# A change to a kernel

A Trainium2 kernel in Tile. Each change is traced through the code before it is run; then its result is given, and at the end why.

## The inputs

From the reference program:

~~~python
D_MODEL = 2048
BATCH = 1
SEQ = 256
DEPTH = 1
HEAD_DIM = 128
SB_HEADS = 8
DSA_HEADS = 8
IDX_HEADS = 16
IDX_DIM = 64
TOPK_MAX = 256
D_FF = 5632
CONV_WIDTH = 3
Q_BLOCK = 128
ROPE_THETA = 10000.0
NORM_EPS = 1e-6
N_MOD = 6
SB_WIDTH = SB_HEADS * HEAD_DIM
DSA_WIDTH = DSA_HEADS * HEAD_DIM
IDX_Q_WIDTH = IDX_HEADS * IDX_DIM
IN_SPLIT_SIZES = (SB_WIDTH, SB_WIDTH, SB_WIDTH, DSA_WIDTH, DSA_WIDTH, DSA_WIDTH,
                  IDX_Q_WIDTH, IDX_DIM, IDX_HEADS, D_MODEL, D_MODEL)
IN_WIDTH = 3 * SB_WIDTH + 3 * DSA_WIDTH + IDX_Q_WIDTH + IDX_DIM + IDX_HEADS + 2 * D_MODEL
CHUNK = 64
N_MIXERS = 4
CONV_KERNEL = 31
LN_EPS = 1e-5
RWKV_HEAD_DIM = 64
RWKV_HEADS = D_MODEL // RWKV_HEAD_DIM
DECAY_LORA = 96
AAA_LORA = 96
GATE_LORA = 256
GN_EPS = 64e-5
SHORT_KERNEL = 3
FOX_HEAD_DIM = 128
FOX_HEADS = D_MODEL // FOX_HEAD_DIM
D_FF_2 = 4 * D_MODEL
RMS_EPS = 1e-6
_drawn_inputs = setup_inputs
def setup_inputs(seed=0):
    out = dict(first_inputs(seed))
    for name, value in second_inputs(seed + 1).items():
        if name != "x":
            out[name + "_2"] = value
    return out
def setup_inputs(seed=0):
    import zlib
    import numpy as np
    out = dict(_drawn_inputs(seed))
    spreads = {}
    factors = {'g_mix': 2.698,
     'g_ffn': 3.582,
     'conv_b': 7.138,
     'norm1_g_2': 4.522,
     'norm2_g_2': 3.437,
     'cc_b_in_2': 4.357,
     'cc_ln_g_2': 4.228,
     'cc_ln_b_2': 4.84,
     'cc_b_out_2': 2.899,
     'final_g_2': 8.16,
     'cc_dw_b_2': 6.233}
    for name, (base, spread) in spreads.items():
        noise = np.random.default_rng([zlib.crc32(name.encode()), seed]).standard_normal(out[name].shape)
        drawn = base * np.exp(spread * noise) if base else spread * noise
        out[name] = jnp.asarray(drawn.astype(out[name].dtype))
    for name, factor in factors.items():
        out[name] = (out[name] * factor).astype(out[name].dtype)
    return out
~~~

## The kernel

This version passes the check below. Parts that the changes do not touch are left out, as marked.

~~~python
from collections import deque
from contextlib import ExitStack
import numpy as np
import concourse.bass as bass
import concourse.tile as tile
from concourse import mybir
from concourse._compat import with_exitstack
F32 = mybir.dt.float32
FR = mybir.dt.float32r
I32 = mybir.dt.int32
AF = mybir.ActivationFunctionType
OP = mybir.AluOpType
AX = mybir.AxisListType
P = 128
S = 256
D = 2048
KD = D // P
# ... lines 18 to 26 left out
NEG = -1.0e30
GONE = -3.0e38
EPS = 1e-6
LN_EPS = 1e-5
MAGIC = 12582912.0
_VEC = [
    ("b_ada", 6 * KD), ("g_mix", KD), ("g_ffn", KD), ("g_final", KD), ("norm1", KD), ("norm2", KD), ("final", KD),
# ... lines 34 to 44 left out
VOFF, NVEC = _offsets(_VEC)
VOFF2, NVEC2 = _offsets(_VEC2)
C_ID, C_TRI, C_ONE, C_SBM, C_DSM, C_INV = 0, 128, 256, 384, 768, 1152
# ... lines 48 to 52 left out
def _constants():
# ... lines 54 to 58 left out
    sb = np.where(i[:, None] >= i[None, :], NEG, 0.0)
    ds = np.where(i[None, :] > i[:, None], NEG, 0.0)
    for o, m in ((C_SBM, sb), (C_DSM, ds)):
# ... lines 62 to 69 left out
    c[:, C_INV + 3] = np.pi / 2
    c[:, C_INV + 4:C_INV + 6] = -0.5
    return c
# ... lines 73 to 79 stand in the diff
    nc = tc.nc
    R = 6
    LA = 2
    WORK = 8
    keep = ctx.enter_context(tc.tile_pool(name="keep", bufs=1))
    raw_p = ctx.enter_context(tc.tile_pool(name="raw", bufs=R))
    wp = ctx.enter_context(tc.tile_pool(name="wp", bufs=LA + 1))
# ... lines 87 to 89 left out
    pg = ctx.enter_context(tc.tile_pool(name="pg", bufs=4, space=bass.MemoryType.PSUM))
    pa = ctx.enter_context(tc.tile_pool(name="pa", bufs=3, space=bass.MemoryType.PSUM))
    vec = keep.tile([P, NVEC], F32, name="vec")
    con = keep.tile([P, NCON], F32, name="con")
    xres = keep.tile([P, KD, S], F32, name="xres")
    mod = keep.tile([P, 6 * KD], F32, name="mod")
    part = keep.tile([P, 2, 6 * KD], F32, name="part")
    aff = keep.tile([P, 5, KD], F32, name="aff")
    small = keep.tile([P, 16 + 2 * KD], F32, name="small")
    posn = keep.tile([P, S], F32, tag="k1", name="posn")
    trig = keep.tile([P, 4, S], F32, name="trig")
    ident = con[:, C_ID:C_ID + P]
    tri = con[:, C_TRI:C_TRI + P]
    ones = con[:, C_ONE:C_ONE + P]
    ones1 = con[:, C_ONE:C_ONE + 1]
    two = {}
    def vcol(name, j):
        if name in VOFF:
            o = VOFF[name] + j
            return vec[:, o:o + 1]
        o = VOFF2[name] + j
        return two["v"][:, o:o + 1]
    def second_vectors():
        v = keep.tile([P, 2048], F32, tag="multi", name="vec2")
        two["v"] = v
        two["pairs"] = [v[:, 1024 + i * 512:1536 + i * 512].rearrange("p (a s) -> p a s", a=2) for i in range(2)]
        two["n"] = 0
        nc.sync.dma_start(out=v[:, 0:NVEC2], in_=t["vec2"])
    def pair_tile():
        two["n"] ^= 1
        return two["pairs"][two["n"]]
    def slot(n, name):
        return sp.tile([P, 8, S], F32, tag=f"s{n}", name=name)
    def abank(name):
        return pa.tile([P, 512], F32, tag="a", name=name)
    def sbank(name):
        return pa.tile([P, 512], F32, tag="st", name=name, bufs=1)
    def tmp(name, cols=384):
        return tp.tile([P, 384], F32, tag="t", name=name, bufs=6)[:, :cols]
    def tmp2(name, cols=384):
        return tp.tile([P, 384], F32, tag="t2", name=name, bufs=5)[:, :cols]
    items = []
    epi = deque()
    bg = deque()
# ... lines 134 to 136 left out
    gseq = [0]
    def issue(u):
        name, k = u
        r = raw_p.tile([P, 1024], F32, tag="raw", name="raw")
        nc.sync.dma_start(out=r, in_=t[name][k])
        raws[u] = r
    def split_w(it):
        r = raws[it.uses]
        it.hi = wp.tile([P, 1024], FR, tag="hi", name="hi")
        it.lo = wp.tile([P, 1024], FR, tag="lo", name="lo")
        nc.scalar.activation(it.hi, r, AF.Copy)
        eng = nc.gpsimd if it.uses[0] == "cc_in" else nc.vector
        eng.tensor_tensor(it.lo, r, it.hi.bitcast(F32), op=OP.subtract)
    class Pairs:
        def __init__(self, n):
            self.t = [None] * n
        def new(self, p):
            self.t[p] = xp.tile([P, 2, 2, S], FR, tag="xs", name="xs")
            return self.t[p]
        def get(self, k, part):
            return self.t[k // 2][:, part, k % 2, :]
# ... lines 158 to 206 stand in the diff
                epi.append((seq, post))
        for gi in range(ng):
            it = Item((w, g * ng + gi), split_w, lambda it, k0=gi * kpg: mm(it, k0))
            if prep:
                it.prep = lambda k0=gi * kpg: prep(k0 // 2)
            if gi == 0:
                it.barrier, it.also = barrier, hook
# ... lines 214 to 219 stand in the diff
            r = raws[u]
            nc.vector.scalar_tensor_tensor(r, r, 1.0, two["c"][:, half * 1024:(half + 1) * 1024],
                                           op0=OP.mult, op1=OP.mult, accum_out=part[:, half, n:n + 1])
        return u, add
    def ada_sum(a, b):
        x, y = a * KD, b * KD
        nc.vector.tensor_tensor(mod[:, x:y], part[:, 0, x:y], part[:, 1, x:y], op=OP.add)
        nc.vector.tensor_tensor(mod[:, x:y], mod[:, x:y], vec[:, VOFF["b_ada"] + x:VOFF["b_ada"] + y], op=OP.add)
    def spread(cols, name):
        ps = abank(name)
        for tb in range(2):
            nc.tensor.matmul(ps[:, tb * P:(tb + 1) * P], cols[:, tb:tb + 1].to_broadcast([P, P]), ident,
                             start=True, stop=True)
        return ps[:, 0:S]
    mh = keep.tile([P, 2], F32, name="mh")
    def rstd(sums, eps, o):
        v = small[:, o:o + 2]
        nc.vector.tensor_scalar(v, sums, 1.0 / D, eps, op0=OP.mult, op1=OP.add)
        nc.gpsimd.tensor_tensor(v, v, mh, op=OP.pow)
        return v
    class Stat:
        EARLY = KD - 4
        def __init__(self, gain=None):
# ... lines 243 to 245 left out
            self.acc = [keep.tile([P, S], F32, name="sqacc", tag=("sq", "k0")[i]) for i in range(self.c)]
            if gain:
                self.rhs = small[:, 16:16 + 2 * KD].rearrange("p (k c) -> p k c", c=2)
                g = vec[:, VOFF[gain]:VOFF[gain] + KD]
                nc.gpsimd.memset(self.rhs[:, :, 0], 1.0)
                nc.gpsimd.tensor_tensor(self.rhs[:, :, 1], g, g, op=OP.mult)
        def add(self, x):
# ... lines 253 to 255 left out
            if j >= self.EARLY:
                s = tmp("sq", S)
                nc.scalar.activation(s, x, AF.Square)
                def late():
                    for tb in range(2):
                        nc.tensor.matmul(self.ps[:, tb * c:(tb + 1) * c], s[:, tb * P:(tb + 1) * P],
                                         ones1 if c == 1 else self.rhs[:, j], start=False, stop=(j == KD - 1),
                                         skip_group_check=True)
                later.append(late)
                return
            for i in range(c):
                sc = 1.0 if i == 0 else vcol(self.gain, j)
                if j == 0:
                    nc.scalar.activation(self.acc[i], x, AF.Square, scale=sc)
                else:
                    s = tmp("sq", S)
                    nc.scalar.activation(s, x, AF.Square, scale=sc)
# ... lines 273 to 275 left out
        def early(self):
            self.ps = sbank("sums")
            for i in range(self.c):
                for tb in range(2):
                    o = tb * self.c + i
                    nc.tensor.matmul(self.ps[:, o:o + 1], self.acc[i][:, tb * P:(tb + 1) * P], ones1,
                                     start=(i == 0 and tb == 0), stop=False, skip_group_check=True)
        def sums(self, i=0):
            return self.ps[:, 0:2 * self.c].rearrange("p (t c) -> p t c", c=self.c)[:, :, i]
    def rope(dst, ps, which, then=None):
        w = tmp("swp", S)
        nc.scalar.activation(w[0:64], ps[64:128], AF.Copy)
        nc.scalar.activation(w[64:128], ps[0:64], AF.Copy)
        nc.vector.tensor_tensor(dst, ps, trig[:, 2 * which], op=OP.mult)
        def rest():
            nc.vector.tensor_tensor(w, w, trig[:, 2 * which + 1], op=OP.mult)
            nc.vector.tensor_tensor(dst, dst, w, op=OP.add)
            if then:
# ... lines 294 to 316 stand in the diff
        for w in range(2):
            ang = trig[:, 2 * w]
            n, mm = trig[:, 2 * w + 1], posn
            nc.gpsimd.tensor_scalar(ang, posf, con[:, C_INV + w:C_INV + w + 1], None, op0=OP.mult)
            nc.gpsimd.tensor_scalar(n, ang, float(1.0 / _TWO_PI), MAGIC, op0=OP.mult, op1=OP.add)
            nc.gpsimd.tensor_scalar(n, n, MAGIC, None, op0=OP.subtract)
            for part in (PI1, PI2, PI3):
# ... lines 324 to 343 stand in the diff
        nc.scalar.activation(a, ang, AF.Abs)
        nc.scalar.activation(s, ang, AF.Sin)
        nc.scalar.activation(trig[:, 2 * w], a, AF.Sin, scale=-1.0, bias=con[:, C_INV + 3:C_INV + 4])
        nc.gpsimd.tensor_scalar(trig[:, 2 * w + 1], s, con[:, C_INV + 2:C_INV + 3], None, op0=OP.mult)
    stage = {}
    def piped(first, second, n):
        begun = set()
        def begin(p):
            if p < n and p not in begun:
                begun.add(p)
                first(p)
        def prep(p):
            begin(p)
            if p == 0:
                second(p)
            begin(p + 1)
            if p:
                second(p)
        return prep
    def h_prep(A, B, ready=None):
        xs = Pairs(KD // 2)
        us = {}
        def first(p):
            if ready:
                ready(p)
            d = xs.new(p)
            rb = stage["r1"]
            us[p] = [tmp("hn", S) for _ in range(2)]
            for i, u in enumerate(us[p]):
                k = 2 * p + i
                nc.vector.scalar_tensor_tensor(u, xres[:, k], A[:, k:k + 1], rb, op0=OP.mult, op1=OP.mult)
                nc.scalar.activation(d[:, 0, i], u, AF.Identity, bias=B[:, k:k + 1])
        def second(p):
            d = xs.t[p]
            for i, u in enumerate(us.pop(p)):
# ... lines 379 to 381 left out
        return xs, piped(first, second, KD // 2 if not ready else 0) if not ready else (lambda p: (first(p), second(p)))
    def g_prep(A):
        xs = Pairs(KD // 2)
        us = {}
        def first(p):
            d = xs.new(p)
            rb = stage["r1"]
            us[p] = u = pair_tile()
            for i in range(2):
                k = 2 * p + i
                nc.vector.scalar_tensor_tensor(u[:, i], xres[:, k], A(k), rb, op0=OP.mult, op1=OP.mult)
            nc.scalar.activation(d[:, 0], u, AF.Copy)
        def second(p):
            d = xs.t[p]
            nc.vector.tensor_tensor(d[:, 1], us.pop(p), d[:, 0].bitcast(F32), op=OP.subtract)
# ... lines 397 to 404 stand in the diff
        k = slice(2 * p, 2 * p + 2)
        q = [x.rearrange("p (a k) -> p a k", a=6)[:, 0:2, k] for x in (mod, part[:, 0], part[:, 1],
                                                                      vec[:, VOFF["b_ada"]:VOFF["b_ada"] + 6 * KD])]
        nc.vector.tensor_tensor(q[0], q[1], q[2], op=OP.add)
        nc.vector.tensor_tensor(q[0], q[0], q[3], op=OP.add)
        nc.vector.scalar_tensor_tensor(aff[:, 0, k], mod[:, KD + 2 * p:KD + 2 * p + 2], 1.0,
                                       vec[:, VOFF["g_mix"] + 2 * p:VOFF["g_mix"] + 2 * p + 2],
# ... lines 412 to 420 stand in the diff
        kr = tmp2("kr", S)
        kie = keep.tile([P, S], F32, tag="k0", name="kie")
        kio = keep.tile([P, S], F32, tag="k1", name="kio")
        wi = keep.tile([P, 2, NIH], F32, name="wi")
        m["kie"], m["kio"], m["wi"] = kie, kio, wi
        m["score"] = keep.tile([P, 384], F32, name="score")
        wit = tmp2("wit", S)
        nc.scalar.activation(wit[0:32], ps[32:64], AF.Copy)
        nc.gpsimd.memset(kie, 0.0)
        nc.gpsimd.memset(kio, 0.0)
        def weights():
            pt = abank("wi")
            for tb in range(2):
                nc.tensor.matmul(pt[:, tb * 32:(tb + 1) * 32], wit[0:32, tb * P:(tb + 1) * P],
                                 ident[0:32, 0:32], start=True, stop=True)
                nc.vector.tensor_scalar(wi[:, tb], pt[:, tb * 32:tb * 32 + NIH], NIH ** -0.5, None, op0=OP.mult)
            for o in (0, 64):
                nc.scalar.activation(kie[o:o + 32], kr[o:o + 32], AF.Copy)
                nc.scalar.activation(kio[o + 32:o + 64], kr[o:o + 32], AF.Copy)
            for h in range(NIH + 1):
                bg.append(lambda h=h: idx_head(h))
            bg.append(lambda: topk(0, 0, P, 0, 4))
            bg.append(lambda: topk(1, P, 384, 0, 4))
            bg.append(lambda: topk(0, 0, P, 4, 8))
            bg.append(lambda: topk(1, P, 384, 4, 8))
            bg.append(select)
        rope(kr, ps, 1, then=lambda: later.append(weights))
    def idx_head(h):
        if h > 0:
# ... lines 450 to 452 left out
            for tb, (x, y) in enumerate(((0, P), (P, 384))):
                nc.vector.scalar_tensor_tensor(sc[:, x:y], r[:, x:y], m["wi"][:, tb, h - 1:h], base[:, x:y],
# ... lines 455 to 458 left out
        q = m["qi"][:, h // 2]
        ps = abank("idx")
        nc.tensor.matmul(ps[:, 0:P], q[:, 0:P], ki[:, 0:P], start=True, stop=True)
        nc.tensor.matmul(ps[:, P:384], q[:, P:S], ki, start=True, stop=True)
        m["rl"] = r = tmp("rl")
        nc.scalar.activation(r, ps[:, 0:384], AF.Relu, scale=0.125)
    def topk(tb, a, b, r0, r1):
        sc = m["score"][:, a:b]
        for _ in range(r0, r1):
# ... lines 468 to 470 left out
    def select():
        sc = m["score"]
        u = tmp("sel")
        nc.vector.tensor_scalar(u, sc, GONE, 1.0, op0=OP.is_equal, op1=OP.subtract)
# ... lines 475 to 496 stand in the diff
            q, k = m["qb"][:, h], m["kb"][:, h]
            ps = abank("lg")
            nc.tensor.matmul(ps[:, 0:P], q[:, 0:P], k[:, 0:P], start=True, stop=True)
            nc.tensor.matmul(ps[:, P:384], q[:, P:S], k, start=True, stop=True)
            l = tmp2("l")
            nc.vector.scalar_tensor_tensor(l, ps[:, 0:384], SC, m["score"], op0=OP.mult, op1=OP.add)
            mx = tp.tile([P, 6], F32, tag="mx", name="mx", bufs=3)
            for b, (x, y) in enumerate(((0, P), (P, 384))):
                nc.vector.tensor_reduce(mx[:, b:b + 1], l[:, x:y], axis=AX.X, op=OP.max, negate=True)
                nc.scalar.activation(l[:, x:y], l[:, x:y], AF.Exp, bias=mx[:, b:b + 1],
                                     accum_out=mx[:, 2 + b:3 + b])
            nc.vector.reciprocal(mx[:, 4:6], mx[:, 2:4])
            for b, (x, y) in enumerate(((0, P), (P, 384))):
                nc.vector.tensor_scalar(l[:, x:y], l[:, x:y], mx[:, 4 + b:5 + b], None, op0=OP.mult)
            m["p", h] = l
        return f
    def dsa_b(h):
        def f():
            l = m.pop(("p", h))
            ps = abank("pt")
            for b in range(3):
                nc.tensor.transpose(ps[:, b * P:(b + 1) * P], l[:, b * P:(b + 1) * P], ident)
            w = tmp2("pT")
            nc.scalar.activation(w, ps[:, 0:384], AF.Copy)
            m["pT", h] = w
        return f
    def dsa_c(h):
        def f():
# ... lines 525 to 531 stand in the diff
            nc.tensor.matmul(ps[:, P:S], v[:, 0, c], w[:, P:2 * P], start=True, stop=False)
            nc.tensor.matmul(ps[:, P:S], v[:, 1, c], w[:, 2 * P:384], start=False, stop=True)
            nc.scalar.activation(m["yb"][:, h], ps[:, 0:S], AF.Copy)
        return f
    def sb_a(h):
        def f():
            if h == 0:
                nc.scalar.preload_act_table_set("natural_log_exp_and_others")
            q, k = m["qa"][:, h], m["ka"][:, h]
            ps = abank("z")
            nc.tensor.matmul(ps[:, 0:S], k[:, 0:P], q, start=True, stop=True)
            nc.tensor.matmul(ps[:, S:384], k[:, P:S], q[:, P:S], start=True, stop=True)
            z = tmp2("z")
            nc.vector.scalar_tensor_tensor(z, ps[:, 0:384], SC, con[:, C_SBM:C_SBM + 384],
                                           op0=OP.mult, op1=OP.add)
            e = tmp("e")
            nc.scalar.activation(e, z, AF.Abs)
            nc.scalar.activation(e, e, AF.Exp, scale=-1.0)
            nc.scalar.activation(e, e, AF.Ln, bias=1.0)
            s = tmp2("sp")
            nc.vector.scalar_tensor_tensor(s, z, 0.0, e, op0=OP.max, op1=OP.add)
            m["z", h] = z, s
        return f
    def sb_b(h):
        def f():
            z, s = m.pop(("z", h))
            ps = abank("suf")
            nc.tensor.matmul(ps[:, 0:384], tri, s, start=True, stop=False)
            nc.tensor.matmul(ps[:, P:S], ones, s[:, S:384], start=False, stop=True)
            nc.vector.tensor_tensor(z, z, ps[:, 0:384], op=OP.subtract)
            nc.scalar.activation(z, z, AF.Exp)
            m["w", h] = z
        return f
    def sb_c(h):
        def f():
# ... lines 567 to 573 stand in the diff
            nc.tensor.matmul(ps[:, P:S], v[:, 1, c], w[:, S:384], start=False, stop=True)
            nc.scalar.activation(m["ya"][:, h], ps[:, 0:S], AF.Copy)
        return f
    def need(name):
        while name not in m:
            bg.popleft()()
    def chain(a, b, c, name):
        for i in range(H + 2):
            if i < H:
                bg.append(a(i))
            if 0 <= i - 1 < H:
                bg.append(b(i - 1))
            if 0 <= i - 2 < H:
                bg.append(c(i - 2))
        bg.append(lambda: m.setdefault(name, True))
# ... lines 589 to 595 stand in the diff
    def sigmoid(name, i):
        def f():
            g = m[f"{name}{i // 2}"][:, 4 * (i % 2):4 * (i % 2) + 4]
            nc.scalar.activation(g, g, AF.Sigmoid)
        return f
    def merge_a(j):
# ... lines 602 to 608 stand in the diff
        def f(outs):
            d = m[f"mg{j // 8}"][:, j % 8]
            u = tmp("mb", S)
            nc.vector.tensor_tensor(u, outs[j % 4], m[f"gb{j // 8}"][:, j % 8], op=OP.mult)
            later.append(lambda: nc.vector.tensor_tensor(d, d, u, op=OP.add))
        return f
    def y_prep(xs, name):
        def prep(p):
            split_x(xs.new(p), m[name][:, 2 * p:2 * p + 2])
        return prep
    def res_epi(j, gain):
        def f(outs):
            nc.vector.scalar_tensor_tensor(xres[:, j], outs[j % 4], gain(j), xres[:, j],
                                           op0=OP.mult, op1=OP.add)
            later.append(lambda st=stage["stats"]: st.add(xres[:, j]))
        return f
    def drain_bg():
        while bg:
            bg.popleft()()
    def new_stats(gain=None):
        stage["stats"] = Stat(gain)
    def fill_ada(first):
        left = deque((n, h) for n in range(2 * KD, 6 * KD) for h in range(2))
        total = len(left)
        span = len(items) - first - 36
        for i in range(first + 2, len(items)):
            while left and (total - len(left)) * span < (i - first - 2) * total:
                items[i].extra.append(ada(*left.popleft()))
# ... lines 637 to 672 stand in the diff
                 [gate_epi(f"{gn}{j // 8}", gslots[gn, j // 8], j) for j in range(4 * i, 4 * i + 4)])
    xs_a, xs_b = Pairs(4), Pairs(4)
    for i in range(4):
        js = range(4 * i, 4 * i + 4)
        at = len(items)
        gemm("w_a", i, H, xs_a, [merge_a(j) for j in js], prep=y_prep(xs_a, "ya") if i == 0 else None,
             barrier=drain_bg if i == 0 else None)
        gemm("w_b", i, H, xs_b, [merge_b(j) for j in js], prep=y_prep(xs_b, "yb") if i == 0 else None)
        items[at + 1].also = sigmoid("ga", i)
        items[at + 3].also = sigmoid("gb", i)
# ... lines 683 to 689 left out
    for i in range(4):
        gemm("w_o", i, KD, xs_o, [res_epi(j, lambda j: aff[:, 1, j:j + 1]) for j in range(4 * i, 4 * i + 4)],
             prep=o_prep if i == 0 else None, hook=o_start if i == 0 else None)
    fill_ada(n0)
    def norm2():
        second_vectors()
        ada_sum(3, 6)
        v = rstd(stage["stats"].sums(), EPS, 0)
        stage["r1"] = spread(v, "rb")
        nc.vector.scalar_tensor_tensor(aff[:, 2], mod[:, 4 * KD:5 * KD], 1.0,
                                       vec[:, VOFF["g_ffn"]:VOFF["g_ffn"] + KD], op0=OP.add, op1=OP.mult)
        nc.vector.tensor_scalar(aff[:, 3], mod[:, 5 * KD:6 * KD], 1.0, None, op0=OP.add)
        m["f"] = [slot(n, "f") for n in (1, 2, 3, 5, 0, 4)]
    def conv3(ps, j, then):
        u = tmp2("cv", S)
        w = [vcol("conv_w", i * 2 * KF + j) for i in range(3)]
        nc.scalar.activation(u, ps, AF.Identity, scale=w[2], bias=vcol("conv_b", j))
# ... lines 707 to 713 left out
    def up_a(g, i):
        def f(outs):
            j = 2 * g + i
            def act():
                s = m["si", j] = tmp("si", S)
                nc.scalar.activation(s, a, AF.Silu)
            a = conv3(outs[i], j, act)
        return f
    def up_b(g, i):
        def f(outs):
            j = 2 * g + i
            b = conv3(outs[2 + i], KF + j, lambda: nc.vector.tensor_tensor(
                m["f"][j // 8][:, j % 8], m.pop(("si", j)), b, op=OP.mult))
        return f
    xs_u, prep_u = h_prep(aff[:, 2], mod[:, 3 * KD:4 * KD])
    for g in range(KF // 2):
        gemm("w_up", g, KD, xs_u, [up_a(g, 0), up_b(g, 0), up_a(g, 1), up_b(g, 1)],
             prep=prep_u if g == 0 else None, barrier=norm2 if g == 0 else None)
    for i in range(4):
# ... lines 733 to 735 left out
        gemm("w_down", i, KF, xs_d, [res_epi(j, lambda j: aff[:, 3, j:j + 1]) for j in range(4 * i, 4 * i + 4)],
             prep=d_prep, hook=(lambda: new_stats("g_final")) if i == 0 else None)
    def norm3():
        st = stage["stats"]
# ... lines 740 to 778 left out
        def f(outs):
            j = 2 * g + i
            s = tmp("sg", S)
            nc.scalar.activation(s, outs[2 + i], AF.Sigmoid, bias=vcol("b_in", KD + j))
            u = tp.tile([P, PAD + S], F32, tag="gu", name="gu", bufs=5)
            nc.gpsimd.memset(u[:, 0:PAD], 0.0)
            m["gu", j] = u
            def rest():
                nc.vector.scalar_tensor_tensor(u[:, PAD:], outs[i], vcol("b_in", j), s, op0=OP.add, op1=OP.mult)
                if i == 1:
                    dconv(g)
            later.append(rest)
# ... lines 791 to 834 left out
    def tap(j, acc, q, bias, last, first=False, dst=None):
        u, w = m["gu", j], vcol("dw", q * KD + j)
        def f():
            a = acc()
            out = a if not last else (cu(j) if dst is None else dst())
            if bias:
                nc.vector.tensor_scalar(out, u[:, q:q + S], w, vcol("dw_b", j), op0=OP.mult, op1=OP.add)
            elif first:
                nc.vector.tensor_scalar(out, u[:, q:q + S], w, None, op0=OP.mult)
            else:
                nc.vector.scalar_tensor_tensor(out, u[:, q:q + S], w, a, op0=OP.mult, op1=OP.add)
# ... lines 846 to 848 left out
        for tb in range(2):
# ... lines 850 to 862 left out
    def middle():
        mu = small[:, 8:10]
        nc.vector.tensor_scalar(mu, m["ln"][:, 4:6], 1.0 / (HALF * P), None, op0=OP.mult)
        def go():
            sb = spread(mu, "mid")
# ... lines 868 to 885 left out
    for g in range(KD // 2):
        gemm("cc_in", g, KD, xs_c, [glu(g, 0), glu(g, 1)],
             prep=prep_c if g == 0 else None, barrier=norm3 if g == 0 else None)
# ... lines 889 to 912 left out
        nc.vector.tensor_tensor(u, u, wide(stage["r1"]), op=OP.mult)
# ... lines 914 to 918 left out
        def f(outs):
            nc.vector.scalar_tensor_tensor(xres[:, j], outs[j % 4], vcol("b_out", j), xres[:, j],
                                           op0=OP.add, op1=OP.add)
            later.append(lambda st=stage["stats"]: st.add(xres[:, j]))
        return f
    for i in range(4):
        gemm("cc_out", i, KD, xs_s, [out_epi(j) for j in range(4 * i, 4 * i + 4)],
             prep=s_prep if i == 0 else None, barrier=ln if i == 0 else None)
# ... lines 927 to 932 left out
        def f(outs):
            r = tmp("rr", S)
            nc.scalar.activation(r, outs[j % 4], AF.Relu)
            later.append(lambda: nc.vector.tensor_tensor(m["hid"][j // 8][:, j % 8], r, outs[j % 4], op=OP.mult))
        return f
    for g in range(KM // 4):
        gemm("w1", g, KD, xs_m, [sq_epi(j) for j in range(4 * g, 4 * g + 4)],
             prep=prep_m if g == 0 else None, barrier=norm4 if g == 0 else None)
    def last_epi(j):
        def f(outs):
            nc.vector.tensor_tensor(xres[:, j], outs[j % 4], xres[:, j], op=OP.add)
            later.append(lambda st=stage["stats"]: st.add(xres[:, j]))
        return f
    for i in range(4):
# ... lines 947 to 949 left out
        gemm("w2", i, KM, xs_w, [last_epi(j) for j in range(4 * i, 4 * i + 4)], prep=w_prep,
             hook=new_stats if i == 0 else None)
    uses, left = [], {}
    for it in items:
        for u in ([it.uses] if it.uses else []) + [u for u, _ in it.extra]:
# ... lines 955 to 958 left out
    order = {u: k for k, u in enumerate(uses)}
    flow = {"issued": R, "done": set()}
    def used(u):
        left[u] -= 1
        if left[u]:
            return
        raws.pop(u)
        flow["done"].add(order[u])
        while flow["issued"] < len(uses) and flow["issued"] - R in flow["done"]:
            issue(uses[flow["issued"]])
            flow["issued"] += 1
    def run_later():
        now = later[:]
        later.clear()
        for f in now:
            f()
    def flush():
        while epi or later:
            run_later()
            if epi:
                epi.popleft()[1]()
    with tc.manual_schedule():
        start()
        n = len(items)
        nsplit = nprep = 0
        for i, it in enumerate(items):
            if it.barrier:
                flush()
# ... lines 987 to 1003 stand in the diff
            if it.also:
                it.also()
            k = 0
            while epi and (k == 0 or len(epi) > 4):
                epi.popleft()[1]()
                k += 1
            if bg and (k == 0 or i % 2):
                bg.popleft()()
            for _ in range(min(len(work), WORK)):
# ... lines 1013 to 1018 stand in the diff
        for g in range(4):
            o = sp.tile([P, 4, S], F32, tag=f"s{g}", name="o")
            for i in range(4):
                j = 4 * g + i
                nc.vector.scalar_tensor_tensor(o[:, i], xres[:, j], vcol("final", j), rb, op0=OP.mult, op1=OP.mult)
# ... lines 1024 to 1034 left out
def _layout(inp):
    w_in = inp["w_in"][0]
    o = np.cumsum([0, 1024, 1024, 1024, 1024, 1024, 1024, 1024, 64, 16, 2048, 2048])
    q_a, k_a, v_a, q_b, k_b, v_b, qi, ki, wi, g_a, g_b = (w_in[:, o[i]:o[i + 1]] for i in range(11))
    qi = qi.reshape(D, 8, 2, 2, 32).transpose(0, 1, 3, 2, 4).reshape(D, 1024)
    a = {"w_in": _retile(np.concatenate([qi, q_b, k_b, v_b, q_a, k_a, v_a, g_a, g_b], axis=1))}
# ... lines 1041 to 1045 left out
    ada = inp["w_ada"][0].reshape(2, 1024, 6 * KD, P)
    a["w_ada"] = np.ascontiguousarray(ada.transpose(2, 0, 3, 1)).reshape(12 * KD, P, 1024)
# ... lines 1048 to 1090 left out
~~~

## The check

Each version is built for the chip and then run in the instruction-level simulator with its race detector on. The run must end, and the outputs must be finite and agree with the reference within bounds. A version can fail by a data race, a semaphore race, a deadlock, NaN or inf, wrong values, a read of memory that it has not written, or a refusal by the build. The simulator fills memory that was never written with NaN and refuses most reads of bytes that still belong to an earlier tile. Tile gives a tile its slot at its first write; tiles of one tag take their slots in the order in which the code first writes them, while other ready work may be reordered; a deadlock over slots is found when the kernel is built.

## Change 1, to the kernel above

~~~diff
--- before.py
+++ after.py
@@ -73,7 +73,7 @@
 class Item:
     def __init__(self, uses, split=None, mm=None):
         self.uses, self.split, self.mm = uses, split, mm
-        self.prep = self.post = self.barrier = self.also = None
+        self.prep = self.post = self.barrier = self.also = self.enter = None
         self.extra = []
 @with_exitstack
 def block_kernel(ctx: ExitStack, tc: tile.TileContext, t):
@@ -158,49 +158,49 @@
     def split_x(dst, src):
         nc.scalar.activation(dst[:, 0], src, AF.Copy)
         nc.vector.tensor_tensor(dst[:, 1], src, dst[:, 0].bitcast(F32), op=OP.subtract)
-    def gemm(w, g, nk, xs, epis, G=4, prep=None, tok=False, barrier=None, post=None, banks=None,
-             hook=None):
+    def products(it, ps, xs, k0, kpg, nk, G, tok):
+        todo = [(kk, i) for kk in range(kpg) for i in range(2 if tok else G)]
+        if k0 + kpg == nk:
+            todo.sort(key=lambda x: (x[1] if tok else x[1] // 2, x[0]))
+        for kk, i in todo:
+            k = k0 + kk
+            xh, xl = xs.get(k, 0), xs.get(k, 1)
+            c = kk * G * P
+            first, last = k == 0, k == nk - 1
+            if tok:
+                b = slice(i * P, (i + 1) * P)
+                wh, wl = it.hi[:, c:c + 512], it.lo[:, c:c + 512]
+                mms = ((xh[:, b], wh), (xh[:, b], wl), (xl[:, b], wh))
+                o = ps[i]
+            else:
+                o = ps[i // 2][:, (i % 2) * S:(i % 2 + 1) * S]
+                wh = it.hi[:, c + i * P:c + (i + 1) * P]
+                wl = it.lo[:, c + i * P:c + (i + 1) * P]
+                mms = ((wh, xh), (wh, xl), (wl, xh))
+                first = first and i % 2 == 0
+            for n, (l, r) in enumerate(mms):
+                nc.tensor.matmul(o, l, r, start=(first and n == 0), stop=(last and n == 2),
+                                 skip_group_check=True)
+    def outputs(ps, G, tok):
+        return ps if tok else [ps[i // 2][:, (i % 2) * S:(i % 2 + 1) * S] for i in range(G)]
+    def finish_epis(seq):
+        while epi and epi[0][0] <= seq:
+            epi.popleft()[1]()
+    def next_group():
+        gseq[0] += 1
+        return gseq[0]
+    def gemm(w, g, nk, xs, epis, G=4, prep=None, tok=False, barrier=None, post=None, hook=None):
         kpg = 1024 // (G * P)
         ng = nk // kpg
-        seq = gseq[0] = gseq[0] + 1
+        seq = next_group()
         st = {}
-        def alloc():
-            while epi and epi[0][0] <= seq - 2:
-                epi.popleft()[1]()
-            n = 2 if (tok or G > 2) else 1
-            st["ps"] = banks() if banks else [pg.tile([P, 512], F32, tag="g", name="g") for _ in range(n)]
         def mm(it, k0):
             if k0 == 0:
-                alloc()
-            ps = st["ps"]
-            todo = [(kk, i) for kk in range(kpg) for i in range(2 if tok else G)]
-            if k0 + kpg == nk:
-                todo.sort(key=lambda x: (x[1] if tok else x[1] // 2, x[0]))
-            for kk, i in todo:
-                k = k0 + kk
-                xh, xl = xs.get(k, 0), xs.get(k, 1)
-                c = kk * G * P
-                if tok:
-                    b = slice(i * P, (i + 1) * P)
-                    wh, wl = it.hi[:, c:c + 512], it.lo[:, c:c + 512]
-                    nc.tensor.matmul(ps[i], xh[:, b], wh, start=(k == 0), stop=False)
-                    nc.tensor.matmul(ps[i], xh[:, b], wl, start=False, stop=False)
-                    nc.tensor.matmul(ps[i], xl[:, b], wh, start=False, stop=(k == nk - 1))
-                else:
-                    o = ps[i // 2][:, (i % 2) * S:(i % 2 + 1) * S]
-                    wh = it.hi[:, c + i * P:c + (i + 1) * P]
-                    wl = it.lo[:, c + i * P:c + (i + 1) * P]
-                    nc.tensor.matmul(o, wh, xh, start=(k == 0 and i % 2 == 0), stop=False,
-                                     skip_group_check=True)
-                    nc.tensor.matmul(o, wh, xl, start=False, stop=False, skip_group_check=True)
-                    nc.tensor.matmul(o, wl, xh, start=False, stop=(k == nk - 1),
-                                     skip_group_check=True)
+                finish_epis(seq - 2)
+                st["ps"] = [pg.tile([P, 512], F32, tag="g", name="g") for _ in range(2 if (tok or G > 2) else 1)]
+            products(it, st["ps"], xs, k0, kpg, nk, G, tok)
         def done():
-            ps = st["ps"]
-            if tok:
-                outs = ps
-            else:
-                outs = [ps[i // 2][:, (i % 2) * S:(i % 2 + 1) * S] for i in range(G)]
+            outs = outputs(st["ps"], G, tok)
             for f in epis:
                 epi.append((seq, lambda f=f: f(outs)))
             if post:
@@ -214,6 +214,56 @@
             if gi == ng - 1:
                 it.post = done
             items.append(it)
+    def lead(w, sets, chunks, xs, prep, feed):
+        nk = KD
+        owner = [None] * 4
+        last_seq = {}
+        def banks(q):
+            if q < 2:
+                return [pg.tile([P, 512], F32, tag="g", name="g") for _ in range(2)]
+            return [abank("v"), abank("v") if q == 2 else sbank("v")]
+        def enter(gr, q, again):
+            def f():
+                finish_epis(owner[q] or 0)
+                gr["ps"] = banks(q)
+                if again:
+                    for b in range(2):
+                        nc.scalar.activation(gr["ps"][b], gr["hold"](b), AF.Copy)
+            return f
+        def leave(gr):
+            def f():
+                for b in range(2):
+                    nc.scalar.activation(gr["hold"](b), gr["ps"][b], AF.Copy)
+            return f
+        def done(gr, q):
+            def f():
+                owner[q] = gr["seq"]
+                outs = outputs(gr["ps"], 4, gr["tok"])
+                for e in gr["epis"]:
+                    epi.append((gr["seq"], lambda e=e: e(outs)))
+                if gr["post"]:
+                    epi.append((gr["seq"], gr["post"]))
+            return f
+        for ci, ch in enumerate(chunks):
+            final = ci == len(chunks) - 1
+            for si, grs in enumerate(sets):
+                order = [(p, q) for p in ch for q in range(4)]
+                if final and si:
+                    order.sort(key=lambda x: x[1])
+                for p, q in order:
+                    gr = grs[q]
+                    it = Item((w, gr["g"] * 8 + p), split_w,
+                              lambda it, gr=gr, p=p: products(it, gr["ps"], xs, 2 * p, 2, nk, 4, gr["tok"]))
+                    if p == ch[0]:
+                        it.enter = enter(gr, q, ci > 0)
+                    if p == ch[-1]:
+                        it.post = done(gr, q) if final else leave(gr)
+                        if final:
+                            gr["seq"] = next_group()
+                    if si == 0 and q == 0:
+                        feed[p] = len(items)
+                        it.prep = lambda p=p: prep(p)
+                    items.append(it)
     def ada(n, half):
         u = ("w_ada", 2 * n + half)
         def add():
@@ -294,23 +344,45 @@
                 then()
         later.append(rest)
     def start():
-        pos = tmp2("pos", S).bitcast(I32)
-        c = two["c"] = keep.tile([P, 2048], F32, tag="multi", name="crow")
         nc.gpsimd.memset(mh, -0.5)
+        row = slot(5, "c")[0:1].rearrange("p a s -> p (a s)")
         nc.sync.dma_start(out=con[:, C_ID:C_SBM], in_=t["con"][:, C_ID:C_SBM])
+        nc.sync.dma_start(out=row, in_=t["c"])
         for q in range(4):
             nc.sync.dma_start(out=xres[:, 4 * q:4 * q + 4], in_=t["x"][:, 4 * q:4 * q + 4])
-            if q < 2:
-                h = slice(q * 1024, (q + 1) * 1024)
-                nc.sync.dma_start(out=c[:, h], in_=t["c"][:, h].broadcast_to([P, 1024]))
-                nc.scalar.activation(c[:, h], c[:, h], AF.Silu)
+        nc.sync.dma_start(out=vec, in_=t["vec"])
         for u in uses[:R]:
             issue(u)
-        nc.sync.dma_start(out=vec, in_=t["vec"])
-        nc.sync.dma_start(out=pos, in_=t["pos"].broadcast_to([P, S]))
+        c = two["c"] = keep.tile([P, 2048], F32, tag="multi", name="crow")
+        for q in range(4):
+            h = slice(q * 512, (q + 1) * 512)
+            ps = pg.tile([P, 512], F32, tag="g", name="c")
+            nc.tensor.matmul(ps, ones[0:1], row[:, h], start=True, stop=True)
+            nc.scalar.activation(c[:, h], ps, AF.Silu)
+        first_stats()
+    def first_stats():
+        sq = [slot(n, "sq") for n in (4, 6)]
+        for q in range(4):
+            x = sq[q // 2]
+            nc.scalar.activation(x[:, 4 * (q % 2):4 * (q % 2) + 4], xres[:, 4 * q:4 * q + 4], AF.Square)
+            if q % 2:
+                nc.vector.tensor_tensor(x[:, 0:4], x[:, 0:4], x[:, 4:8], op=OP.add)
+        a = sq[0]
+        nc.vector.tensor_tensor(a[:, 0:4], a[:, 0:4], sq[1][:, 0:4], op=OP.add)
+        nc.vector.tensor_tensor(a[:, 0:2], a[:, 0:2], a[:, 2:4], op=OP.add)
+        ps = sbank("sums0")
+        for j in range(2):
+            for tb in range(2):
+                nc.tensor.matmul(ps[:, tb:tb + 1], a[:, j, tb * P:(tb + 1) * P], ones1,
+                                 start=(j == 0 and tb == 0), stop=(j == 1), skip_group_check=True)
+        v = rstd(ps[:, 0:2], EPS, 0)
+        stage["r1"] = keep.tile([P, S], F32, tag="sq", name="rb0")
+        nc.scalar.activation(stage["r1"], spread(v, "rb"), AF.Copy)
+    def more_constants():
         nc.sync.dma_start(out=con[:, C_SBM:], in_=t["con"][:, C_SBM:])
-        first_stats()
-        stage["pos"] = pos
+        stage["pos"] = tmp2("pos", S).bitcast(I32)
+        nc.sync.dma_start(out=stage["pos"], in_=t["pos"].broadcast_to([P, S]))
+        bg.append(angles)
     def angles():
         posf = tmp2("posf", S)
         nc.gpsimd.tensor_copy(posf, stage["pos"])
@@ -324,20 +396,6 @@
                 nc.gpsimd.tensor_scalar(mm, n, part, None, op0=OP.mult)
                 nc.gpsimd.tensor_tensor(ang, ang, mm, op=OP.subtract)
             nc.gpsimd.tensor_scalar(ang, ang, 3.1415925, -3.1415925, op0=OP.min, op1=OP.max)
-    def first_stats():
-        ps = sbank("sums0")
-        for j in range(KD):
-            s = tmp("sq", S)
-            nc.scalar.activation(s, xres[:, j], AF.Square)
-            for tb in range(2):
-                nc.tensor.matmul(ps[:, tb:tb + 1], s[:, tb * P:(tb + 1) * P], ones1,
-                                 start=(j == 0 and tb == 0), stop=(j == KD - 1), skip_group_check=True)
-        stage["sums0"] = ps
-    def first_rstd():
-        v = rstd(stage["sums0"][:, 0:2], EPS, 0)
-        stage["r1"] = keep.tile([P, S], F32, tag="sq", name="rb0")
-        nc.scalar.activation(stage["r1"], spread(v, "rb"), AF.Copy)
-        angles()
     def tables(w):
         ang = trig[:, 2 * w]
         a, s = tmp("ta", S), tmp("ts", S)
@@ -397,8 +455,6 @@
         return xs, piped(first, second, KD // 2)
     m = {}
     def first_norm(p):
-        if p == 0:
-            first_rstd()
         if p == 4:
             bg.append(lambda: tables(1))
             bg.append(lambda: tables(0))
@@ -412,9 +468,7 @@
                                        op0=OP.add, op1=OP.mult)
     def qi_epi(j):
         def f(outs):
-            if "qi" not in m:
-                m["qi"] = slot(0, "qi")
-            rope(m["qi"][:, j], outs[j % 4], 1)
+            rope(place("qi", 0)[:, j], outs[j % 4], 1)
         return f
     def kw_epi(outs):
         ps = outs[0]
@@ -475,22 +529,30 @@
         nc.vector.scalar_tensor_tensor(sc, u, -NEG, con[:, C_DSM:C_DSM + 384], op0=OP.mult, op1=OP.add)
     def rope_epi(name, sl, j):
         def f(outs):
-            if name not in m:
-                m[name] = slot(sl, name)
-            rope(m[name][:, j], outs[j % 4], 0)
-        return f
+            rope(place(name, sl)[:, j], outs[j % 4], 0)
+        return f
+    def place(name, sl):
+        if name not in m:
+            m[name] = slot(sl, name)
+        return m[name]
     def copy_epi(name, sl, j):
         def f(outs):
-            if name not in m:
-                m[name] = slot(sl, name)
-            nc.scalar.activation(m[name][:, j], outs[j % 4], AF.Copy)
-        return f
+            nc.scalar.activation(place(name, sl)[:, j], outs[j % 4], AF.Copy)
+        return f
+    def tokens(name, sl):
+        if name not in m:
+            m[name] = slot(sl, name).rearrange("p a s -> p (a s)").rearrange("p (b c) -> p b c", b=2)
+        return m[name]
     def tok_epi(name, sl, g, tb):
         def f(outs):
-            if name not in m:
-                m[name] = slot(sl, name).rearrange("p a s -> p (a s)").rearrange("p (b c) -> p b c", b=2)
-            nc.scalar.activation(m[name][:, tb, g * 512:(g + 1) * 512], outs[tb], AF.Copy)
-        return f
+            nc.scalar.activation(tokens(name, sl)[:, tb, g * 512:(g + 1) * 512], outs[tb], AF.Copy)
+        return f
+    def tok_group(name, sl, g, i):
+        return {"g": g, "tok": True, "epis": [tok_epi(name, sl, i, tb) for tb in range(2)], "post": None,
+                "hold": lambda b: tokens(name, sl)[:, b, i * 512:(i + 1) * 512]}
+    def row_group(name, sl, g, i, epi, post=None):
+        return {"g": g, "tok": False, "epis": [epi(j) for j in range(4 * i, 4 * i + 4)], "post": post,
+                "hold": lambda b: place(name, sl)[:, 4 * i + 2 * b:4 * i + 2 * b + 2].rearrange("p a s -> p (a s)")}
     SC = 128 ** -0.5
     def dsa_a(h):
         def f():
@@ -525,7 +587,7 @@
             w = m.pop(("pT", h))
             v = m["vb"]
             if "yb" not in m:
-                m["yb"] = slot(4, "yb")
+                m["yb"] = slot(5, "yb")
             ps = abank("yb")
             c = slice(h * P, (h + 1) * P)
             nc.tensor.matmul(ps[:, 0:P], v[:, 0, c], w[:, 0:P], start=True, stop=True)
@@ -567,7 +629,7 @@
             w = m.pop(("w", h))
             v = m["va"]
             if "ya" not in m:
-                m["ya"] = slot(0, "ya")
+                m["ya"] = slot(4, "ya")
             ps = abank("ya")
             c = slice(h * P, (h + 1) * P)
             nc.tensor.matmul(ps[:, 0:S], v[:, 0, c], w[:, 0:S], start=True, stop=False)
@@ -589,7 +651,7 @@
     def gate_epi(name, sl, j):
         def f(outs):
             if name not in m:
-                need("sb" if name == "gb1" else "dsa")
+                need("sb" if name[1] == "a" else "dsa")
                 m[name] = slot(sl, name)
             nc.scalar.activation(m[name][:, j % 8], outs[j % 4], AF.Copy)
         return f
@@ -602,7 +664,7 @@
         def f(outs):
             n = f"mg{j // 8}"
             if n not in m:
-                m[n] = slot(6 + j // 8, n)
+                m[n] = slot((0, 3)[j // 8], n)
             nc.vector.tensor_tensor(m[n][:, j % 8], outs[j % 4], m[f"ga{j // 8}"][:, j % 8], op=OP.mult)
         return f
     def merge_b(j):
@@ -637,36 +699,35 @@
         assert not left
     W = "w_in"
     xs_h, prep_h = h_prep(aff[:, 0], mod[:, 0:KD], ready=first_norm)
-    gemm(W, 0, KD, xs_h, [qi_epi(j) for j in range(4)], prep=prep_h)
-    gemm(W, 1, KD, xs_h, [qi_epi(j) for j in range(4, 8)])
-    for i in range(2):
-        gemm(W, 6 + i, KD, xs_h, [tok_epi("vb", 3, i, tb) for tb in range(2)], tok=True,
-             banks=(lambda: [abank("v"), abank("v")]) if i == 0 else (lambda: [abank("v"), sbank("v")]))
-    lead = items[:]
-    items.clear()
+    def sb_start():
+        chain(sb_a, sb_b, sb_c, "sb")
+    sets = [
+        [tok_group("vb", 3, 6 + i, i) for i in range(2)] + [tok_group("va", 7, 12 + i, i) for i in range(2)],
+        [row_group("qi", 0, i, i, qi_epi) for i in range(2)]
+        + [row_group("qa", 5, 8 + i, i, lambda j: copy_epi("qa", 5, j)) for i in range(2)],
+        [row_group("ka", 6, 10 + i, i, lambda j: copy_epi("ka", 6, j), sb_start if i else None) for i in range(2)]
+        + [row_group("qb", 1, 2 + i, i, lambda j: rope_epi("qb", 1, j)) for i in range(2)],
+    ]
+    chunks = [[0], [1, 2], [3, 4], [5, 6, 7]]
     it = Item(None)
     it.extra = [ada(n, h) for n in (KD, 0, KD + 1, 1) for h in range(2)]
     items.append(it)
-    for p in range(KD // 2):
-        for g in range(4):
-            it = lead[8 * g + p]
-            if p + 1 < KD // 2:
-                n = 2 * p + 2 + g // 2 + KD * (1 - g % 2)
-                it.extra = [ada(n, 0), ada(n, 1)]
-            items.append(it)
-    n0 = len(items)
+    feed = {}
+    lead(W, sets, chunks, xs_h, prep_h, feed)
+    items[4].also = more_constants
+    a = 1
+    for ch in chunks[1:]:
+        us = [(n, h) for p in ch for n in (KD + 2 * p, 2 * p, KD + 2 * p + 1, 2 * p + 1) for h in range(2)]
+        b = feed[ch[-1]] + 1
+        for k, u in enumerate(us):
+            items[a + k * (b - a) // len(us)].extra.append(ada(*u))
+        a = b
+    n0 = a
     gemm("w_kw", 0, KD, xs_h, [kw_epi], G=1)
-    for name, g, sl in (("qb", 2, 1), ("kb", 4, 2)):
-        for i in range(2):
-            gemm(W, g + i, KD, xs_h, [rope_epi(name, sl, j) for j in range(4 * i, 4 * i + 4)],
-                 post=(lambda: chain(dsa_a, dsa_b, dsa_c, "dsa")) if (name, i) == ("kb", 1) else None)
-    for name, g, sl in (("qa", 8, 5), ("ka", 10, 6)):
-        for i in range(2):
-            gemm(W, g + i, KD, xs_h, [copy_epi(name, sl, j) for j in range(4 * i, 4 * i + 4)])
     for i in range(2):
-        gemm(W, 12 + i, KD, xs_h, [tok_epi("va", 7, i, tb) for tb in range(2)], tok=True,
-             post=(lambda: chain(sb_a, sb_b, sb_c, "sb")) if i else None)
-    gslots = {("ga", 0): 1, ("ga", 1): 2, ("gb", 0): 3, ("gb", 1): 5}
+        gemm(W, 4 + i, KD, xs_h, [rope_epi("kb", 2, j) for j in range(4 * i, 4 * i + 4)],
+             post=(lambda: chain(dsa_a, dsa_b, dsa_c, "dsa")) if i else None)
+    gslots = {("ga", 0): 6, ("ga", 1): 7, ("gb", 0): 1, ("gb", 1): 2}
     for gn, g in (("ga", 14), ("gb", 18)):
         for i in range(4):
             gemm(W, g + i, KD, xs_h,
@@ -987,17 +1048,24 @@
                 it.barrier()
             while nsplit < n and nsplit <= i + LA:
                 x = items[nsplit]
+                for u, f in x.extra:
+                    f()
+                    used(u)
+                if nprep == nsplit and (nprep == i or not x.barrier):
+                    if x.prep:
+                        x.prep()
+                    nprep += 1
                 if x.split:
                     x.split(x)
                     used(x.uses)
-                for u, f in x.extra:
-                    f()
-                    used(u)
                 nsplit += 1
-            while nprep < n and nprep <= i + LA and (nprep == i or not items[nprep].barrier):
+            while nprep < nsplit and (nprep == i or not items[nprep].barrier):
                 if items[nprep].prep:
                     items[nprep].prep()
                 nprep += 1
+            if it.enter:
+                it.enter()
+                it.enter = None
             if it.mm:
                 it.mm(it)
             run_later()
@@ -1013,6 +1081,10 @@
                 work.popleft()()
             if it.post:
                 it.post()
+            for x in items[i + 1:i + 3]:
+                if x.enter:
+                    x.enter()
+                    x.enter = None
         flush()
         v = rstd(stage["stats"].sums(), EPS, 0)
         rb = spread(v, "rb")
~~~

### Trace

1. The hunks in order.
- `Item` gains `enter`.
- `gemm` is split into `products`, `outputs`, `finish_epis` and `next_group`; the `banks` argument goes.
- New `lead` runs three sets of four groups over p-chunks, spilling partial sums to SBUF with `leave` and reloading them with `enter`. It uses four `pg` banks, three of tag "a" and one of tag "st".
- `start` broadcasts `c` from one row by K=1 matmul. `first_stats` folds squares in slots 4 and 6 and then forms `r1`.
- `more_constants` moves the rest of `con` and `pos` later; `first_rstd` goes.
- `place`, `tokens`, `tok_group` and `row_group` are added. `yb` moves to slot 5, `ya` to 4, `mg` to 0 and 3, the gates to 6, 7, 1, 2.
- The item list is rebuilt with `sets`, `chunks`, `feed` and spread `ada` extras.
- The main loop runs extras, then prep, then split, and enters items two ahead.

2. Does `start` read only written data? `ones` lies in columns 256 to 383 of `con`, inside the first DMA `C_ID:C_SBM`. `row` is slot 5, partition 0, 2048 columns. The four broadcasts each write a full [128, 512] bank with start=True and stop=True. The SBM, DSM and INV columns come from `more_constants` at item 4, which pushes `angles` only after its DMAs. This closes.

3. Does each `first_norm(p)` find its ada columns? p=0 is served by item 0. `feed` is 1, 13, 17, 37, 41, 61, 65, 69. Chunk [1, 2] spreads 16 units from a=1 to b=18: p=1 ends at 1+7·17//16 = 8, p=2 at 16. Chunk [3, 4], from 18 to 42, ends at 28 and 40. Chunk [5, 6, 7], 24 units from 42 to 70, ends at 42+23·28//24 = 68, before 69. Each end stands on an earlier item than its feed, so all are in time.

4. Do reloaded partial sums survive? `enter` writes PSUM with ScalarE, and the next matmul has start=False. The Trainium skill's PSUM page says ScalarE leaves the written-bits alone, so they must already be set. In chunk 0 a tok group starts each whole 512-column bank. A row group starts with the left half only, and the right half then overwrites where bits are clear and sets them. So every bank leaves chunk 0 with all 512 columns set. The spread in `first_stats` precedes chunk 0. Until set 2 of the last chunk no other "a" or "st" user appears: `angles` and `tables` use no PSUM. The bits hold, unless `sb_a` (start=True, 384 columns) comes before the last `enter`. Step 7 gives that order.

5. Do spilled banks rotate without blocking? In chunk 0, set 0 is items 1 to 4 and set 1 is items 5 to 8. q2 of set 1 (item 7) is entered after item 5, and its predecessor left at item 3. q3 (item 8) is entered after item 6; its predecessor left at item 4. Each release is emitted before the next claim. This closes for the spilling chunks.

6. Slot tags: `yb` takes slot 5 from `qa`. `qa` is last read in `sb_a(7)`, and the sb chain enters `bg` before the index heads and the dsa chain. `ga` in 6 and 7 needs "sb"; `gb` in 1 and 2 needs "dsa". `mg` in 0 and 3 follows `drain_bg`, after `qi` and `vb`. These close.

7. The tail of `lead`, where `sb_start` hangs on `ka` while qb's groups run. Item numbers: one item 0, then 12+24+24 items, so the last chunk starts at 61. Set 0 is 61–72, set 1 is 73–84, set 2 is 85–96, sorted by q: q0 85–87, q1 88–90, q2 91–93, q3 94–96. The popping rule is `while epi and (k == 0 or len(epi) > 4)`.
- Set 0 pushes two epilogues at each of 69, 70, 71, 72; after 72 there are 5. 73→4, 74→3, 75→2, plus four is 6.
- The pattern 6→4→3→2, plus four, repeats. After 87 there are 6. 88→4, 89→3, 90→2, plus five (ka4–7 and `sb_start`) is 7.
- 91 pops three →4; 92→3, after which q3 (item 94) is entered; 93→2 [ka7, sb_start], plus qb0–3 is 6.
- 94 pops ka7 and `sb_start` →4, so `chain` fills `bg`. k is 2 and 94 is even, so `bg` waits.
- 95 pops qb0 →3. 95 is odd, so `if bg and (k == 0 or i % 2)` runs `sb_a(0)`.
q3 was entered after 92, so the bits of step 4 are safe.

8. Which banks of tag "a" are free at item 95? `return [abank("v"), abank("v") if q == 2 else sbank("v")]` gives q2 two and q3 one, and `pa` has `bufs=3`. q2's first bank holds outputs 0 and 1. qb0 has been emitted, but qb1 is popped only at item 96, and qb2 and qb3 after it. q3's bank still awaits the products of item 96. So all three are held when `sb_a(0)` asks for `ps = abank("z")`.

9. Could the wait resolve by itself? Emitted order on PE: z's matmuls, then item 96's products. On ScalarE: `sb_a`'s `nc.scalar.activation(e, z, AF.Abs)`, then qb1's rope copies `nc.scalar.activation(w[0:64], ps[64:128], AF.Copy)`. z needs q2's first bank released; the release needs qb1's copies; those stand behind Abs on ScalarE; Abs needs z. VectorE closes the same ring: z's `scalar_tensor_tensor` stands ahead of qb1's multiply. The Trainium skill's tensor engine page gives ScalarE and VectorE strict FIFO queues, so hardware does not pass over the wait.

10. Might the builder move qb1 ahead of Abs? The program runs under `tc.manual_schedule()`, and `finish_epis` before the bank claims of `gemm` and `enter` emits the old readers first, which fits an order taken as written. The definition of `manual_schedule` is not printed, so some doubt stays. `enter` protects only its own claims by `finish_epis(owner[q] or 0)`; nothing does so for `sb_a`.

11. `bg` holds nothing ahead of `sb_a(0)`: `angles` went at item 4, and the tables were pushed by the prep of p=4 near item 41 and popped while no epilogue stood.

12. Weighing: the ada timing, bits, slots and constants close. The one fault found is the cycle over tag "a" at item 95, fixed by loop counts and not by timing. The forecast is a slot deadlock found at build; if the builder reorders ready work past the blocked matmul, a pass would follow.

Verdict before the run: it deadlocks (chance of passing: 27 in 100).

### Result

The version deadlocked.

~~~text
DeadlockException: Deadlock detected!
Tile z_3345 (needed by I-3346, InstMatmult from kernel.py::604) is waiting for a slot of tag 'a' of pool 'pa' (bufs=3); all of that tag's slots are held by v_3127, v_3128, v_3235.
Tile raw_3361 (needed by I-3362, InstDMACopy from kernel.py::141) is waiting for a slot of tag 'raw' (without tag= or offset=, a tile's tag is its name) of pool 'raw' (bufs=6); all of that tag's slots are held by raw_3244, raw_3246, raw_3278, raw_3280, raw_3312, raw_3314.
If the tiles on a line above must be live at the same time, raise bufs= for their tag or give some of them another tag.
  line 1159, in kernel: build(nc, {n: (a.shape, a.dtype) for n, a in arrays.items()})
  line 1152, in build: with tile.TileContext(nc) as tc:
~~~

## Trying a fix

Steps 7 to 9 found it: z_3345 is the bank of `sb_a(0)` at item 95; v_3127, v_3128 are q2's, v_3235 is q3's. The raw line follows from that stall. The patch starts the sb chain after qb's readers, and after `kr` and `wit`: `weights` supplies both.

~~~diff
--- before.py
+++ after.py
@@ -492,4 +492,5 @@
                 nc.scalar.activation(kie[o:o + 32], kr[o:o + 32], AF.Copy)
                 nc.scalar.activation(kio[o + 32:o + 64], kr[o:o + 32], AF.Copy)
+            chain(sb_a, sb_b, sb_c, "sb")
             for h in range(NIH + 1):
                 bg.append(lambda h=h: idx_head(h))
@@ -700,11 +701,9 @@
     W = "w_in"
     xs_h, prep_h = h_prep(aff[:, 0], mod[:, 0:KD], ready=first_norm)
-    def sb_start():
-        chain(sb_a, sb_b, sb_c, "sb")
     sets = [
         [tok_group("vb", 3, 6 + i, i) for i in range(2)] + [tok_group("va", 7, 12 + i, i) for i in range(2)],
         [row_group("qi", 0, i, i, qi_epi) for i in range(2)]
         + [row_group("qa", 5, 8 + i, i, lambda j: copy_epi("qa", 5, j)) for i in range(2)],
-        [row_group("ka", 6, 10 + i, i, lambda j: copy_epi("ka", 6, j), sb_start if i else None) for i in range(2)]
+        [row_group("ka", 6, 10 + i, i, lambda j: copy_epi("ka", 6, j)) for i in range(2)]
         + [row_group("qb", 1, 2 + i, i, lambda j: rope_epi("qb", 1, j)) for i in range(2)],
     ]
~~~

`kw_epi` follows all qb epilogues and pops at item 99; `weights` runs at 101, so the q2 and q3 readers precede the first z. The chain needs all five "t2" slots, and `kr` and `wit` have had their last uses emitted by then. The order sb, index heads, dsa stays, so slot 5 still passes from qa to yb. The risk is a later deadlock or wrong value that this one hid, in lines left out. Chance of passing: 80 in 100.

The patched version passed the check.

The run confirms that the deadlock is gone; nothing was run on a chip. The patch cures the fault for the check, but gives up the overlap of the sb chain with items 95 to 100. Posting the chain behind qb's second group would start it sooner: `sb_start` and `kw_epi` would both be popped at item 99, `sb_a(0)` would run at 99 and `sb_a(1)` at 100, with `weights` only at 101. This was not run. In "after qb's readers, and after `kr` and `wit`", the message bears on the first half alone: it shows tag "a" (and "raw"), not "t2". The first half asks more than tag "a" needs: the first z needs one free slot of the three, and q2's first bank has all its readers written once qb1 is popped.

## Why change 1 failed

The deciding rule comes from the message and the order in the code: under `tc.manual_schedule()` the bank claim of z was not served by releases written after it.

Before the change, only the two vb token groups borrowed "a" banks, and both sb and dsa chains were posted behind later groups. No chain step could claim a bank while a borrowed one still awaited its readers. `finish_epis` in `enter` guards only the claims made there.

On a chip. The build stops while the instructions are being ordered, so no program exists and nothing reaches a chip.

The trace in hindsight. Steps 7 to 9 decided it: the pop counts and the three "a" slots held at item 95. Recounted: feeds 1, 13, 17, 37, 41, 61, 65, 69; ada ends 8, 16, 28, 40, 68; queue lengths 6, 4, 3, 2, then 7, 4, 3, 6, 4, 3. Step 10 rested on the unprinted definition of `manual_schedule`; the result settles that qb1's readers were not moved ahead of the z matmul. The closures in steps 2 to 6 were not run in the failing version, since the build stopped. The patched version keeps the lines they rest on, and the order of sb, index heads and dsa, and its check reported no second fault.

To carry over. When accumulator banks are borrowed from a tag that background work also claims, check that at each claim of that work at least one slot of the tag has its last reader already written. Queueing the callback that starts the work behind the last reader of every borrowed bank is enough as far as the borrowed banks of that tag go, but more than the rule asks of them; banks that the work itself still holds, and the other tags that it claims, need the same check. Count the epilogue pops by hand to see which claim is written first.
